# A change to a kernel

A Trainium2 kernel in Tile. Each change is traced through the code before it is run; then its result is given, and at the end why.

## The inputs

From the reference program:

~~~python
D_MODEL = 1024
BATCH = 1
SEQ = 512
DEPTH = 1
CHUNK = 64
Q_BLOCK = 128
FOX_HEADS = 8
FOX_HEAD_DIM = 64
FOX_WIDTH = FOX_HEADS * FOX_HEAD_DIM
MLSTM_HEADS = 4
MLSTM_INNER = D_MODEL
MLSTM_V_DIM = MLSTM_INNER // MLSTM_HEADS
MLSTM_QK_DIM = MLSTM_V_DIM // 2
CONV_WIDTH = 4
D_FF = -(-(8 * D_MODEL) // (3 * 256)) * 256
FOX_FORGET_BIAS = 3.0
MLSTM_FORGET_BIAS = 3.0
LN_EPS = 1e-5
IN_SPLITS = (FOX_WIDTH, FOX_WIDTH, FOX_WIDTH, FOX_HEADS,
             MLSTM_INNER, MLSTM_INNER, MLSTM_HEADS, MLSTM_HEADS, MLSTM_INNER,
             D_MODEL, D_MODEL)
D_IN = sum(IN_SPLITS)
kernel_name = "hybrid_fox_mlstm_adaln_deepnorm_block"
_first_inputs = setup_inputs
_narrow_inputs = setup_inputs
~~~

The reference program's inputs, by name, type and shape:

~~~text
x: float32 [1, 512, 1024]
c: float32 [1, 1024]
w_ada: float32 [1, 1024, 6144]
b_ada: float32 [1, 6144]
w_in: float32 [1, 1024, 6672]
b_in: float32 [1, 6672]
conv_w: float32 [1, 4, 1024]
conv_b: float32 [1, 1024]
w_mq: float32 [1, 4, 256, 128]
w_mk: float32 [1, 4, 256, 128]
mh_norm_g: float32 [1, 1024]
w_pa: float32 [1, 512, 1024]
w_pb: float32 [1, 1024, 1024]
w_out: float32 [1, 1024, 1024]
ln1_g: float32 [1, 1024]
ln1_b: float32 [1, 1024]
w_ffn_in: float32 [1, 1024, 5632]
w_ffn_down: float32 [1, 2816, 1024]
ln2_g: float32 [1, 1024]
ln2_b: float32 [1, 1024]
~~~

## The kernel

This version passes the check below. Parts that the changes do not touch are left out, as marked.

~~~python
import math
from contextlib import ExitStack
import concourse.bass as bass
import concourse.tile as tile
from concourse import bass_utils, mybir
from concourse._compat import with_exitstack
F32 = mybir.dt.float32
F32R = mybir.dt.float32r
BF16 = mybir.dt.bfloat16
AF = mybir.ActivationFunctionType
ALU = mybir.AluOpType
PSUM = bass.MemoryType.PSUM
DRAM = bass.MemoryType.DRAM
P = 128
D = 1024
S = 512
KT = 8
TB = 4
DFF = 2816
FT = DFF // P
NH = 8
MH = 4
QK_OFF = {"fq": 0, "fk": 512, "mu": 1544, "mo": 3600, "ga": 4624, "gb": 5648}
FM_BIAS = {"fq": 0, "fk": 4, "mu": 8, "mo": 16, "ga": 24, "gb": 32}
GV = 528
GVH = 264
EPS = 1e-5
# ... lines 28 to 34 stand in the diff
    out = [("start", k) for k in range(KT)]
    out += [("gv", j) for j in range(4)]
    def mu(h):
        return [("mu", 2 * h), ("mu", 2 * h + 1)]
    def mvqk(h):
        return [("mv", 2 * h), ("mv", 2 * h + 1), ("mqk", h)]
    out += mvqk(0)
    out += [("fq", 2), ("fk", 2)]
# ... lines 43 to 57 left out
    out += [("wo", k) for k in range(KT)]
    for f in range(FT):
        out += [("fg", f), ("fu", f)]
    for q in range(4):
        out += [("dn", q * 6 + j) for j in range(6)]
    return out
def chunk_width(key):
    n, i = key
    if n == "start":
        return len(START) * P
    if n == "gv":
        return 2 * GV
    if n == "mqk":
        return 512
    if n == "pa":
        return 512
    if n == "dn" and i % 6 == 5:
# ... lines 75 to 81 stand in the diff
    V, A, G, T = nc.vector, nc.scalar, nc.gpsimd, nc.tensor
    const = ctx.enter_context(tc.tile_pool(name="const", bufs=1))
    dram = ctx.enter_context(tc.tile_pool(name="dram", bufs=1, space=DRAM))
# ... lines 85 to 103 stand in the diff
    conv_b = colt[:, 120:128]
# ... lines 105 to 111 stand in the diff
    o = 0
    for key in PLAN:
        offs[key] = o
# ... lines 115 to 120 stand in the diff
        if key in (("wo", 6), ("wo", 7)):
            raw = adap.tile([P, VW], F32, tag="adaw", name=f"raw{i}", bufs=2)
        else:
            raw = stp.tile([P, CW], F32, tag="raw", name=f"raw{i}", bufs=3)
        st["dma"] = nc.sync.dma_start(raw[:, :w], wpk[offs[key]:offs[key] + P * w].rearrange("(p w) -> p w", p=P))
# ... lines 126 to 136 stand in the diff
            emit_chunk(st["n"])
            st["n"] += 1
    def get(key, ahead=AHEAD):
        prefetch(key, ahead)
        return st["tiles"].pop(key)
    def mm3(ps, lhs, rhs, first, last, pin=False):
        lh, ll = lhs
        rh, rl = rhs
        m = T.matmul(ps, lh, rh, start=first, stop=False)
        if pin:
            tc.keep_in_program_order(m)
        T.matmul(ps, lh, rl, start=False, stop=False)
        T.matmul(ps, ll, rh, start=False, stop=last)
    def split(hi, lo, src):
# ... lines 151 to 156 stand in the diff
            V.bn_stats(stt[:, h, :], src[:, h * 512:(h + 1) * 512])
        return stt
    def ln_finish(stt):
        mv = small.tile([P, 2], F32, tag="lnmv", name="lnmv")
        V.bn_aggr(mv, stt)
        rs = small.tile([P, 1], F32, tag="lnrs", name="lnrs")
        V.tensor_scalar(rs, mv[:, 1:2], EPS, None, ALU.add)
        G.tensor_tensor(rs, rs, mhalf, ALU.pow)
        return mv[:, 0:1], rs
    def nmr(mu_, rs):
        t = small.tile([P, 1], F32, tag="nmr", name="nmr")
        V.tensor_scalar(t, mu_, rs, -1.0, ALU.mult, ALU.mult)
        return t
    def after(ins, prev):
        tc.add_manual_dep(ins.ins, prev.ins.name, mybir.DependencyInfo(mybir.DependencyClass.NoSync, mybir.DependencyReason.DATA), reason="issue order")
        return ins
    def scope(**kw):
        e = ExitStack()
        return e, e.enter_context(tc.tile_pool(**kw))
    h_s, hp = scope(name="hp", bufs=1)
    hhi = hp.tile([P, KT, S], F32R, name="hhi")
    hlo = hp.tile([P, KT, S], F32R, name="hlo")
# ... lines 179 to 184 stand in the diff
    def s_tile(name):
        return ps.tile([P, S], F32, tag="s", name=name)
    def tr_tile(name):
        return ps.tile([P, S], F32, tag="tr", name=name)
    def o_tile(name):
        return ps.tile([P, S], F32, tag="o", name=name)
    rot = {"i": 0}
# ... lines 192 to 198 stand in the diff
        e = bg["e"]
        bg["e"] += 1
        pool = xs if e < 16 and e % 4 >= 2 else adap
        wt = pool.tile([P, VW], F32, tag="adaw", name=f"adaw{e}", bufs=2)[:, 0:D]
        tc.keep_in_program_order(nc.sync.dma_start(wt, wada[e]))
        return e, wt
    def ada_reduce(e, wt, pin=False):
        t = small.tile([P, 1], F32, tag="adas", name=f"adas{e}")
        r_ = V.tensor_tensor_reduce(wt, wt, cb, 1.0, 0.0, ALU.mult, ALU.add, t)
# ... lines 208 to 213 stand in the diff
    ks = {}
    qs = {}
    mup = {}
    def evac_fm(name, b, ps):
        bc = FM_BIAS[name] + b
        bias = b_in[:, bc:bc + 1]
        halves = (slice(0, 64), slice(64, 128))
        if name == "fq":
            for hh in range(2):
                own, oth = halves[hh], halves[1 - hh]
                th = fox.tile([P, S], F32R, tag=f"qh{hh}", name=f"qh{hh}_{b}")
                tl = fox.tile([P, S], F32R, tag=f"ql{hh}", name=f"ql{hh}_{b}")
                A.activation(th[own, :], ps[own, :], AF.Identity, bias=bias[own])
                V.scalar_tensor_tensor(tl[own, :], ps[own, :], bias[own], th[own, :].bitcast(F32), ALU.add, ALU.subtract)
                nc.gpsimd.dma_start(th[oth, :], th[own, :])
                nc.gpsimd.dma_start(tl[oth, :], tl[own, :])
                qs[2 * b + hh] = (th, tl)
        elif name == "fk":
            for hh in range(2):
                own, oth = halves[hh], halves[1 - hh]
                t = fox.tile([P, S], F32R, tag=f"k{hh}", name=f"k{hh}_{b}")
                A.activation(t[own, :], ps[own, :], AF.Identity, bias=bias[own])
                V.scalar_tensor_tensor(t[oth, :], ps[own, :], bias[own], t[own, :].bitcast(F32), ALU.add, ALU.subtract)
                ks[2 * b + hh] = t
        elif name == "mu":
            t = mla.tile([P, S + 3], F32, tag="mup", name=f"mup{b}", bufs=3)
            G.memset(t[:, 0:3], 0.0)
            A.activation(t[:, 3:], ps, AF.Identity, bias=b_in[:, bc:bc + 1])
            mup[b] = t
        elif name == "mo":
# ... lines 244 to 247 left out
            A.activation(t, ps, AF.Tanh, bias=halfc[:, bc:bc + 1], scale=0.5)
            V.tensor_scalar(t, t, 1.0, halfc[:, 40 + b:41 + b], ALU.add, ALU.mult)
            return t
    xs_s, xs = scope(name="xs", bufs=4)
    crow = xs.tile([1, D], F32, name="crow", bufs=1)
    nc.sync.dma_start(crow, c.rearrange("(a d) -> a d", a=1))
    xts = []
    for tb in range(TB):
        xt = xs.tile([P, D], F32, tag="xt", name=f"xt{tb}")
        tc.keep_in_program_order(nc.sync.dma_start(xt, x[tb * P:(tb + 1) * P, :]))
        xts.append(xt)
    aw = [ada_load(), ada_load()]
    tc.keep_in_program_order(nc.sync.dma_start(colt, cols))
    for hf in range(2):
        s_ = slice(hf * S, hf * S + S)
# ... lines 263 to 301 stand in the diff
    V.tensor_scalar(halfc[:, 0:40], b_in, 0.5, None, ALU.mult)
    V.tensor_scalar(halfc[:, 40:48], mh_g, 0.5, None, ALU.mult)
# ... lines 304 to 309 stand in the diff
        return hhi[:, k, sl], hlo[:, k, sl]
    def gemm_fm(name, b):
        hi, lo = get((name, b))
        if name in ("ga", "gb") and b > 1:
            for _ in range(3):
                ada_block()
        ps = acc_tile(f"{name}{b}")
        for k in range(KT):
            s_ = slice(k * P, (k + 1) * P)
            mm3(ps, (hi[:, s_], lo[:, s_]), hk(k), k == 0, k == KT - 1)
            if k in (3, KT - 1):
# ... lines 321 to 324 left out
    def fill(n):
        while n > 0 and queue:
            try:
                next(queue[0])
                n -= 1
            except StopIteration:
                queue.pop(0)
    def drain():
        fill(10 ** 6)
    gvt = [fox.tile([P, GVH], F32, tag="pT", name=f"gvt{i}") for i in range(2)]
    for i in range(2):
        after(nc.sync.dma_start(gvt[i], gvb[i * GVH:(i + 1) * GVH].partition_broadcast(P)), st["dma"])
    mvt = {0: fox.tile([P, S], F32, tag="mvt", name="mvt0", bufs=1)}
    after(nc.sync.dma_start(mvt[0], mvb[0:S].partition_broadcast(P)), st["dma"])
    gpre = fox.tile([P, TB, 16], F32, name="gpre", bufs=1)
    v = fox.tile([P, TB, 512], F32, tag="v", name="v", bufs=1)
    gvw = [get(("gv", j), ahead=0) for j in range(4)]
    gv_bank = (acc_tile, acc_tile, s_tile, s_tile, acc_tile, acc_tile, o_tile, o_tile)
    def gv_half(hf, *tbs_):
        pg = {tb: gv_bank[hf * TB + tb](f"gv{hf}{tb}") for tb in tbs_}
        for j in range(4):
            hi, lo = gvw[j]
# ... lines 347 to 350 left out
        for tb in tbs_:
# ... lines 352 to 356 left out
    for tb in range(TB):
# ... lines 358 to 363 left out
    A.activation(g1_, g1_, AF.Exp, scale=-1.0)
    gate_act = A.activation(g1_, g1_, AF.Ln, bias=1.0)
    V.scalar_tensor_tensor(lf, gpre[:, :, 0:12], 0.0, g1_, ALU.min, ALU.subtract)
    for tb in range(2, TB):
# ... lines 368 to 381 left out
    for tb in range(TB):
# ... lines 383 to 391 left out
    for tb in range(TB):
# ... lines 393 to 395 left out
    A.activation(em, em, AF.Exp, scale=-1.0)
    nM = fox.tile([4, S], F32, tag="pT", name="nM")
# ... lines 398 to 400 left out
    def conv(b):
# ... lines 402 to 407 left out
        A.activation(th, xc, AF.Tanh, scale=0.5)
# ... lines 409 to 411 left out
        hi = mla.tile([P, S], F32R, tag="uhi", name=f"uhi{b}")
        lo = mla.tile([P, S], F32R, tag="ulo", name=f"ulo{b}")
# ... lines 414 to 424 left out
        A.activation(t, gemm_done.pop((name, f)), AF.Tanh, bias=halfc[:, bc:bc + 1], scale=0.5)
# ... lines 426 to 437 left out
    def prep(h):
# ... lines 439 to 443 left out
        for tb in range(TB):
            ps = acc_tile(f"mv{h}_{tb}")
            for k in range(KT):
                hi, lo = (w0, w1)[k // 4]
                s_ = slice((k % 4) * 256, (k % 4) * 256 + 256)
# ... lines 449 to 454 left out
        hi, lo = get(("mqk", h))
        for i, dst in ((0, mq), (1, mk)):
            ps = acc_tile(f"mqk{h}_{i}")
            for k in range(2):
                s_ = slice((i * 2 + k) * P, (i * 2 + k + 1) * P)
                uh, ul = us[2 * h + k]
                mm3(ps, (hi[:, s_], lo[:, s_]), (uh, ul), k == 0, k == 1)
            t = mla.tile([P, S], F32, tag=f"qk{i}", name=f"qk{i}_{h}")
            A.copy(t, ps)
            dst[h] = t
        yield
    def fox_scores(h):
        fb = fox.tile([P, S], F32, tag="fb", name=f"fb{h}")
        nc.scalar.dma_start(fb, rowd[4 + h:5 + h, :].rearrange("a s -> (a s)").partition_broadcast(P))
        qh, ql = qs[h]
        kt = ks[h]
        Ps = []
        for qb in range(TB):
            n = (qb + 1) * P
            m = max(n, 256)
            ps = s_tile(f"fs{h}_{qb}")
            T.matmul(ps[:, :m], qh[:, qb * P:n], kt[:, :m], start=True, stop=False)
            T.matmul(ps[:, :m], ql[:, qb * P:n], kt[:, :m], start=False, stop=False)
            T.matmul(ps[:, qb * P:n], identb, maskb, start=False, stop=True)
            L = fox.tile([P, n], F32, tag=f"L{qb}", name=f"L{h}_{qb}")
            mx = small.tile([P, 1], F32, tag="mx", name=f"mx{h}_{qb}")
            V.tensor_tensor_reduce(L, ps[:, :n], fb[:, :n], -0.125, 3.0e38, ALU.add, ALU.min, mx)
            sm = small.tile([P, 1], F32, tag="sm", name=f"sm{h}_{qb}")
            A.activation(L, L, AF.Exp, bias=mx, scale=-1.0, accum_out=sm)
            V.reciprocal(sm, sm)
# ... lines 485 to 524 stand in the diff
    hm = hmp.tile([P, KT, S], F32, name="hm")
    mlb_s, mlb = scope(name="mlb", bufs=2, side="right")
    mvt[1] = mlb.tile([P, S], F32, tag="mvt", name="mvt1", bufs=1)
    nc.sync.dma_start(mvt[1], mvb[S:D].partition_broadcast(P))
    SSC = 0.25 * 128 ** -0.5
    def ml_scores(h):
        nb = mlb.tile([P, S], F32, tag="nb", name=f"nb{h}")
        nc.scalar.dma_start(nb, rowd[h:h + 1, :].rearrange("a s -> (a s)").partition_broadcast(P))
        Ws = []
        for j in range(TB):
            n = S - j * P
            E = mlb.tile([P, n], F32, tag="E", name=f"E{h}_{j}")
            A.activation(E, nb[:, j * P:], AF.Exp, bias=gc[:, j, h:h + 1])
            G.affine_select(out=E[:, 0:P], in_=E[:, 0:P], pattern=[[1, P]], compare_op=ALU.is_ge, fill=0.0, base=0, channel_multiplier=-1)
            ps = s_tile(f"ms{h}_{j}")
            T.matmul(ps[:, :n], mk[h][:, j * P:(j + 1) * P], mq[h][:, j * P:], start=True, stop=True)
            V.scalar_tensor_tensor(E, ps[:, :n], SSC, E, ALU.mult, ALU.mult)
            Eh = mlb.tile([P, n], F32R, tag=f"Eh{j}", name=f"Eh{h}_{j}")
            El = mlb.tile([P, n], F32R, tag=f"El{j}", name=f"El{h}_{j}")
            split(Eh, El, E)
            Ws.append((Eh, El))
        return Ws
    def ml_num(h, tb, Ws):
        po = o_tile(f"mn{h}_{tb}")
        for j in range(tb + 1):
            s_ = slice((tb - j) * P, (tb - j + 1) * P)
            mm3(po[:, 0:258], [w[:, s_] for w in Ws[j]], [t[:, j, :] for t in vx[h]], j == 0, j == tb)
        stt = small.tile([P, 6], F32, tag="mst", name=f"mst{h}_{tb}")
        V.bn_stats(stt, po[:, 0:256])
        mv = small.tile([P, 2], F32, tag="mmv", name=f"mmv{h}_{tb}")
        V.bn_aggr(mv, stt)
# ... lines 556 to 569 left out
    for h in range(MH):
        while h not in mk:
# ... lines 572 to 576 left out
        for tb in range(TB):
            fill(1)
            nxt = ml_num(h, tb + 1, Ws) if tb + 1 < TB else None
# ... lines 580 to 586 left out
        for i in range(2):
            b = 2 * h + i
            V.tensor_tensor(hm[:, b, :], tr[i], mot.pop(b), ALU.mult)
    drain()
    mlb_s.close()
    hml_s, hml = scope(name="hml", bufs=1, side="right")
    hmhi = [hml.tile([P, S], F32R, name=f"hmhi{b}") for b in range(KT)]
    hmlo = [hml.tile([P, S], F32R, name=f"hmlo{b}") for b in range(KT)]
    for b in range(KT):
        split(hmhi[b], hmlo[b], hm[:, b, :])
    def pb_block(f):
        pb = s_tile(f"pb{f}")
        hi, lo = get(("pb", f))
        for k in range(KT):
            s_ = slice(k * P, (k + 1) * P)
            mm3(pb, (hi[:, s_], lo[:, s_]), (hmhi[k], hmlo[k]), k == 0, k == KT - 1)
        tb_ = tbs.pop(f)
        V.scalar_tensor_tensor(tb_, tb_, 1.0, pb, ALU.add, ALU.mult)
        yt = tb_ if f > 0 else hml.tile([P, S], F32, tag="gb", name="y0", bufs=2)
        V.tensor_tensor(yt, tb_, tas.pop(f), ALU.add)
        return yt
    for f in range(KT):
# ... lines 609 to 611 left out
        pa = s_tile(f"pa{f}")
        hi, lo = get(("pa", f))
        for k in range(4):
            s_ = slice(k * P, (k + 1) * P)
            mm3(pa, (hi[:, s_], lo[:, s_]), (atthi[:, k, :], attlo[:, k, :]), k == 0, k == 3)
        V.scalar_tensor_tensor(tas[f], tas[f], 1.0, pa, ALU.add, ALU.mult)
        if f > 0:
            yt = pb_block(f - 1)
# ... lines 620 to 625 stand in the diff
    split(yhi[:, KT - 1, :], ylo[:, KT - 1, :], pb_block(KT - 1))
    while bg["e"] < 48:
        ada_block()
    V.tensor_scalar(sc2p, mods[:, 24:32], 1.0, None, ALU.add)
    V.tensor_scalar(mods[:, 16:24], mods[:, 16:24], 0.5, None, ALU.mult)
    grow = dram.tile([2, 8, P], F32, name="grow")
    for i, c0 in ((0, 16), (1, 40)):
        pg = tr_tile(f"pg{i}")
        T.transpose(pg[0:8, 0:P], mods[:, c0:c0 + 8], ident)
        gt = small.tile([8, P], F32, tag="gt", name=f"gt{i}", bufs=1)
        V.tensor_copy(gt, pg[0:8, 0:P])
        nc.sync.dma_start(grow[i], gt)
    hml_s.close()
    hm_s.close()
    mix_s.close()
    x1_s, x1p = scope(name="x1p", bufs=1, side="right")
    xz = [x1p.tile([P, D], F32, name=f"xz{tb}") for tb in range(TB)]
# ... lines 643 to 648 stand in the diff
    ws = [get(("wo", k), ahead=0) for k in range(4)]
    nc.sync.dma_start(g1b, grow[0].rearrange("a b -> (a b)").partition_broadcast(P))
    nc.sync.dma_start(xz[0], x[0:P, :])
    ws += [get(("wo", k), ahead=0) for k in range(4, KT)]
    after(nc.sync.dma_start(l1g, lnp[0].partition_broadcast(P)), st["dma"])
    after(nc.sync.dma_start(l1b, lnp[1].partition_broadcast(P)), st["dma"])
    for tb in range(1, TB):
        after(nc.sync.dma_start(xz[tb], x[tb * P:(tb + 1) * P, :]), st["dma"])
    zst = [small.tile([P, 2, 6], F32, tag="zst", name=f"zst{tb}") for tb in range(TB)]
    def resid1(tb, half, ps):
        s_ = slice(half * S, half * S + S)
        t = lnq.tile([P, S], F32, tag="zt", name=f"zt{half}{tb}", bufs=2)
        V.tensor_tensor(t, ps, g1b[:, s_], ALU.mult)
        V.scalar_tensor_tensor(xz[tb][:, s_], xz[tb][:, s_], ALPHA, t, ALU.mult, ALU.add)
        V.bn_stats(zst[tb][:, half, :], xz[tb][:, s_])
    def wo_mm(ps, half, k, tb, first, last, pin):
        hi, lo = ws[k]
        s_ = slice(half * S, half * S + S)
        ts_ = slice(tb * P, (tb + 1) * P)
        mm3(ps, (yhi[:, k, ts_], ylo[:, k, ts_]), (hi[:, s_], lo[:, s_]), first, last, pin)
    wops, seen = {}, {}
    def wo_seg(half, tb, ks_):
        if (half, tb) not in wops:
            wops[(half, tb)] = acc2(f"wo{half}{tb}")
        for k in ks_:
            n = seen.get((half, tb), 0)
            wo_mm(wops[(half, tb)], half, k, tb, n == 0, n == KT - 1, k == ks_[0])
            seen[(half, tb)] = n + 1
    xhs = {}
    def ln1_a(tb):
        mu_, rs = ln_finish(zst[tb])
        V.scalar_tensor_tensor(xz[tb], xz[tb], mu_, l1g, ALU.subtract, ALU.mult)
        V.scalar_tensor_tensor(xz[tb], xz[tb], rs, l1b, ALU.mult, ALU.add)
        mu_, rs = ln_finish(ln_stats(xz[tb]))
        xh = lnq.tile([P, D], F32, tag="xh", name=f"xh{tb}")
        A.activation(xh, xz[tb], AF.Identity, bias=nmr(mu_, rs), scale=rs)
        xhs[tb] = xh
# ... lines 686 to 692 stand in the diff
                T.transpose(pt[:, i * P:(i + 1) * P], xh[:, (g * 4 + i) * P:(g * 4 + i + 1) * P], ident)
            for i in range(4):
                d = g * 4 + i
                s_ = slice(i * P, (i + 1) * P)
                sh, sc = mods[:, 32 + d:33 + d], sc2p[:, d:d + 1]
                A.activation(h32[:, d, :] if tb < TB - 1 else hhi[:, d, ts_], pt[:, s_], AF.Identity, bias=sh, scale=sc)
                if tb == TB - 1:
# ... lines 700 to 708 stand in the diff
    wo_seg(0, 1, lo4)
    wo_seg(0, 0, hi4)
    resid1(0, 0, wops[(0, 0)])
    wo_seg(1, 0, hi4)
    resid1(0, 1, wops[(1, 0)])
    ln1_a(0)
    wo_seg(0, 1, hi4)
    resid1(1, 0, wops[(0, 1)])
    wo_seg(1, 1, all8)
    resid1(1, 1, wops[(1, 1)])
    ln1_a(1)
    wo_seg(0, 2, all8)
    resid1(2, 0, wops[(0, 2)])
    ln1_b(0)
    wo_seg(1, 2, all8)
    resid1(2, 1, wops[(1, 2)])
    ln1_a(2)
    wo_seg(0, 3, lo4)
    ln1_b(1)
    wo_seg(1, 3, lo4)
    NF0 = 3
    first = []
    for k, key in enumerate((("fg", 2), ("fu", 2))):
        st["resident"][key] = tuple(lnq.tile([P, D], F32R, tag=f"wr{n}{4 + k}", name=f"f{n}{k}") for n in ("h", "l"))
    for f in range(NF0):
        with tc.high_priority():
            w_ = get(("fg", f), ahead=0), get(("fu", f), ahead=0)
        first.append((*w_, acc2(f"fg{f}"), acc2(f"fu{f}")))
    wo_seg(0, 3, hi4)
    resid1(3, 0, wops[(0, 3)])
    wo_seg(1, 3, hi4)
    resid1(3, 1, wops[(1, 3)])
    ln1_a(3)
    def ffn_mm(ps, w, sl, pin=False, ks_=range(KT)):
        hi, lo = w
# ... lines 744 to 791 stand in the diff
        s_ = slice((k % 4) * 256, (k % 4) * 256 + 256)
        ts_ = slice(tb * P, (tb + 1) * P)
# ... lines 794 to 800 stand in the diff
    for q in range(4):
        pss = [acc2(f"dn{q}{tb}") for tb in range(TB)]
        kl = FT if q < 3 else 8
# ... lines 804 to 809 stand in the diff
            ws = [get(("dn", q * 6 + j), ahead=0) for j in range(2, 6)]
        for tb in range(TB):
            for k in range(kl, FT):
                dn_mm(pss[tb], k, tb, ws[k // 4 - 2])
            resid2(tb, q, pss[tb])
            if q < 3:
                continue
            mu_, rs = ln_finish(dst_[tb])
            for hf in range(2):
                s_ = slice(hf * S, hf * S + S)
                V.scalar_tensor_tensor(xz[tb][:, s_], xz[tb][:, s_], mu_, l2g[:, s_], ALU.subtract, ALU.mult)
                V.scalar_tensor_tensor(xz[tb][:, s_], xz[tb][:, s_], rs, l2b[:, s_], ALU.mult, ALU.add)
                nc.sync.dma_start(out[tb * P:(tb + 1) * P, s_], xz[tb][:, s_])
    f_s.close()
    a_s.close()
    x1_s.close()
def _layout(inp):
# ... lines 827 to 836 left out
    def chunk(key):
        n, i = key
        if n == "start":
            return np.concatenate([w_in[i * P:(i + 1) * P, QK_OFF[m] + b * P:QK_OFF[m] + (b + 1) * P] for m, b in START], axis=1)
        if n == "gv":
            return rows(wgv, 2 * i, 2 * i + 2, 0, GV)
        if n in QK_OFF:
            return fm(w_in, QK_OFF[n] + i * P)
        if n == "mv":
            c0 = 2568 + (i // 2) * 256
            return rows(w_in, (i % 2) * 4, (i % 2) * 4 + 4, c0, c0 + 256)
        if n == "mqk":
            return np.concatenate([fm(f["w_mq"][i], 0), fm(f["w_mk"][i], 0)], axis=1)
        if n == "pa":
            return fm(f["w_pa"], i * P)
        if n == "pb":
            return fm(f["w_pb"], i * P)
        if n == "wo":
            return rows(f["w_out"], i, i + 1, 0, D)
        if n == "fg":
            return fm(f["w_ffn_in"], i * P)
        if n == "fu":
            return fm(f["w_ffn_in"], DFF + i * P)
        q, j = divmod(i, 6)
        return rows(f["w_ffn_down"], 4 * j, min(4 * j + 4, FT), q * 256, q * 256 + 256)
    parts = []
    for key in PLAN:
# ... lines 864 to 866 left out
    wpk = np.concatenate(parts)
    order = [b for k in range(8) for b in (8 + k, k)] + list(range(16, 24)) + list(range(32, 40)) + list(range(24, 32)) + list(range(40, 48))
# ... lines 869 to 882 left out
def kernel(**inputs):
# ... lines 884 to 888 left out
    for name in _INS:
        a = np.ascontiguousarray(laid[name])
        arrays[f"in_{name}_dram"] = a
        args.append(nc.dram_tensor(f"in_{name}_dram", a.shape, mybir.dt.from_np(a.dtype), kind="ExternalInput").ap())
    args.append(nc.dram_tensor("out_0_dram", (S, D), F32, kind="ExternalOutput").ap())
# ... lines 894 to 897 left out
~~~

## The check

Each version is built for the chip and then run in the instruction-level simulator with its race detector on. The run must end, and the outputs must be finite and agree with the reference within bounds. A version can fail by a data race, a semaphore race, a deadlock, NaN or inf, wrong values, a read of memory that it has not written, or a refusal by the build. The simulator fills memory that was never written with NaN and refuses most reads of bytes that still belong to an earlier tile. Tile gives a tile its slot at its first write; tiles of one tag take their slots in the order in which the code first writes them, while other ready work may be reordered; a deadlock over slots is found when the kernel is built.

## Change 1, to the kernel above

~~~diff
--- before.py
+++ after.py
@@ -28,7 +28,7 @@
 ALPHA = 2.0 ** 0.25
 NEG = -1.0e30
 CW = 1056
-WW = 1064
+CS = 1088
 VW = TB * 258
 START = [("mu", 0), ("mu", 1), ("fq", 0), ("fk", 0), ("fq", 1), ("fk", 1)]
 def plan():
@@ -75,7 +75,8 @@
         return 512
     return 1024
 PLAN = plan()
-POOL_LO = [("start", k) for k in range(KT)] + [("fg", 0), ("fu", 0), ("fg", 1), ("fu", 1)]
+POOL_LO = [("start", 0)]
+LATE_LO = [(n, f) for f in range(3) for n in ("fg", "fu")]
 @with_exitstack
 def block_kernel(ctx, tc, x, c, wada, wpk, cols, gvb, mvb, lnp, out):
     nc = tc.nc
@@ -85,19 +86,12 @@
     ident = const.tile([P, P], F32, name="ident")
     G.memset(ident, 0.0)
     G.affine_select(out=ident, in_=ident, pattern=[[-1, P]], compare_op=ALU.not_equal, fill=1.0, base=0, channel_multiplier=1)
-    tri = const.tile([P, P], F32, name="tri")
-    G.memset(tri, 1.0)
-    G.affine_select(out=tri, in_=tri, pattern=[[1, P]], compare_op=ALU.is_ge, fill=0.0, base=0, channel_multiplier=-1)
     ones = const.tile([P, P], F32, name="ones")
     G.memset(ones, 1.0)
-    identb = const.tile([P, P], BF16, name="identb")
-    G.tensor_copy(identb, ident)
-    maskb = const.tile([P, P], BF16, name="maskb")
-    G.memset(maskb, 0.0)
-    G.affine_select(out=maskb, in_=maskb, pattern=[[-1, P]], compare_op=ALU.is_ge, fill=NEG, base=0, channel_multiplier=1)
     mhalf = const.tile([P, 1], F32, name="mhalf")
     G.memset(mhalf, -0.5)
     colt = const.tile([P, cols.shape[1]], F32, name="colt")
+    const.tile([P, 32], F32, name="padC")
     b_ada = colt[:, 0:48]
     b_in = colt[:, 48:88]
     conv_w = colt[:, 88:120]
@@ -105,7 +99,6 @@
     mh_g = colt[:, 128:136]
     halfc = const.tile([P, 48], F32, name="halfc")
     mods = const.tile([P, 48], F32, name="mods")
-    sc1p = const.tile([P, 8], F32, name="sc1p")
     sc2p = const.tile([P, 8], F32, name="sc2p")
     stp = ctx.enter_context(tc.tile_pool(name="stp", bufs=4))
     offs = {}
@@ -115,6 +108,10 @@
         o += P * chunk_width(key)
     st = {"n": 0, "tiles": {}, "resident": {}}
     AHEAD = 3
+    def w_off(key):
+        if key[0] in ("gv", "mv") or key in (("fg", 0), ("fu", 0), ("fg", 1), ("fu", 1)):
+            return 0
+        return 16
     def emit_chunk(i):
         key = PLAN[i]
         w = chunk_width(key)
@@ -126,11 +123,18 @@
         if key in st["resident"]:
             hi, lo = st["resident"][key]
         else:
-            hi = stp.tile([P, WW], F32R, tag="whi", name=f"whi{i}")
-            lo = stp.tile([P, WW], F32R, tag="wlo", name=f"wlo{i}")
+            hi, lo = (stp.tile([P, CS], F32R, tag=t_, name=f"{t_}{i}")[:, w_off(key):w_off(key) + w] for t_ in ("whi", "wlo"))
         st["hi"] = A.copy(hi[:, :w], raw[:, :w])
-        (G if key in POOL_LO else V).tensor_tensor(lo[:, :w], raw[:, :w], hi[:, :w].bitcast(F32), ALU.subtract)
+        if key in LATE_LO:
+            late.append((lo[:, :w], raw[:, :w], hi[:, :w]))
+        else:
+            (G if key in POOL_LO else V).tensor_tensor(lo[:, :w], raw[:, :w], hi[:, :w].bitcast(F32), ALU.subtract)
         st["tiles"][key] = (hi, lo)
+    late = []
+    def late_lo(n):
+        for _ in range(n):
+            lo, raw, hi = late.pop(0)
+            V.tensor_tensor(lo, raw, hi.bitcast(F32), ALU.subtract)
     def prefetch(key, ahead):
         i = PLAN.index(key)
         while st["n"] < min(len(PLAN), i + 1 + ahead):
@@ -151,6 +155,7 @@
         A.copy(hi, src)
         V.tensor_tensor(lo, src, hi.bitcast(F32), ALU.subtract)
     small = ctx.enter_context(tc.tile_pool(name="small", bufs=4))
+    small.tile([P, 32], F32, name="padS", bufs=1)
     def ln_stats(src):
         stt = small.tile([P, 2, 6], F32, tag="lnst", name="lnst")
         for h in range(2):
@@ -179,6 +184,7 @@
     mix_s, mix = scope(name="mix", bufs=1, side="right")
     atthi = mix.tile([P, 4, S], F32R, name="atthi")
     attlo = mix.tile([P, 4, S], F32R, name="attlo")
+    mix.tile([P, 16], F32, name="padM")
     ps = ctx.enter_context(tc.tile_pool(name="ps", bufs=2, space=PSUM))
     def acc_tile(name):
         return ps.tile([P, S], F32, tag="acc", name=name)
@@ -192,7 +198,7 @@
     def acc2(name):
         rot["i"] += 1
         return (acc_tile, s_tile, o_tile)[rot["i"] % 3](name)
-    cb = const.tile([P, D], F32, name="cb")
+    cb = mix.tile([P, D], F32, name="cb")
     bg = {"e": 0}
     ada_s, adap = scope(name="ada", bufs=2)
     def ada_load():
@@ -208,6 +214,12 @@
         if pin:
             tc.keep_in_program_order(r_)
         V.tensor_tensor(mods[:, e:e + 1], t, b_ada[:, e:e + 1], ALU.add)
+    def ada_pair(*loads):
+        t = small.tile([P, 2], F32, tag="adap", name=f"adap{loads[0][0]}", bufs=2)
+        for j, (_, wt) in enumerate(loads):
+            V.tensor_tensor_reduce(wt, wt, cb, 1.0, 0.0, ALU.mult, ALU.add, t[:, j:j + 1])
+        e = loads[0][0]
+        V.tensor_tensor(mods[:, e:e + 2], t, b_ada[:, e:e + 2], ALU.add)
     def ada_block():
         if bg["e"] < 48:
             ada_reduce(*ada_load())
@@ -263,39 +275,38 @@
         pc = tr_tile(f"pc{hf}")
         T.matmul(pc, ones[0:1, :], crow[:, s_], start=True, stop=True)
         A.activation(cb[:, s_], pc, AF.Silu)
+    G.tensor_scalar(b_ada[:, 0:16:2], b_ada[:, 0:16:2], 1.0, None, ALU.add)
     for tb in range(TB):
         xt = xts[tb]
-        mu_, rs = ln_finish(ln_stats(xt))
-        if tb == 3:
-            ada_reduce(*aw[0], True)
-        if tb == 1:
-            V.tensor_scalar(xt, xt, mu_, rs, ALU.subtract, ALU.mult)
-        else:
-            tc.keep_in_program_order(A.activation(xt, xt, AF.Identity, bias=nmr(mu_, rs), scale=rs))
-    ada_reduce(*aw[1], True)
+        mv = small.tile([P, 2], F32, tag="lnmv", name=f"xmv{tb}")
+        V.bn_aggr(mv, ln_stats(xt))
+        rs = small.tile([P, 1], F32, tag="lnrs", name=f"xrs{tb}")
+        G.tensor_scalar(rs, mv[:, 1:2], EPS, None, ALU.add)
+        pw = G.tensor_tensor(rs, rs, mhalf, ALU.pow)
+        nm = small.tile([P, 1], F32, tag="nmr", name=f"xnm{tb}")
+        G.tensor_scalar(nm, mv[:, 0:1], rs, -1.0, ALU.mult, ALU.mult)
+        tc.keep_in_program_order(A.activation(xt, xt, AF.Identity, bias=nm, scale=rs))
     accs = [(acc_tile, s_tile, o_tile)[i // 2](f"st_{n}{b}") for i, (n, b) in enumerate(START)]
     def xtr(k):
         pt = tr_tile(f"xtr{k}")
         for tb in range(TB):
             T.transpose(pt[:, tb * P:(tb + 1) * P], xts[tb][:, k * P:(k + 1) * P], ident)
         return pt
+    ada_pair(*aw)
     pts = [xtr(0)]
     for k in range(KT):
         if k > 0:
-            ada_block()
-            ada_block()
+            ada_pair(ada_load(), ada_load())
         hi, lo = get(("start", k), ahead=0)
         if k + 1 < KT:
             pts.append(xtr(k + 1))
         pt = pts[k]
-        V.tensor_scalar(sc1p[:, k:k + 1], mods[:, 2 * k:2 * k + 1], 1.0, None, ALU.add)
-        A.activation(hhi[:, k, :], pt, AF.Identity, bias=mods[:, 2 * k + 1:2 * k + 2], scale=sc1p[:, k:k + 1])
+        sc, sh = mods[:, 2 * k:2 * k + 1], mods[:, 2 * k + 1:2 * k + 2]
+        A.activation(hhi[:, k, :], pt, AF.Identity, bias=sh, scale=sc)
         ht = xs.tile([P, S], F32, tag="ht", name=f"ht{k}", bufs=2)
-        ht0 = A.activation(ht, pt, AF.Identity, bias=mods[:, 2 * k + 1:2 * k + 2], scale=sc1p[:, k:k + 1])
+        A.activation(ht, pt, AF.Identity, bias=sh, scale=sc)
         V.tensor_tensor(hlo[:, k, :], ht, hhi[:, k, :].bitcast(F32), ALU.subtract)
         prefetch(("start", k), 1 if k < KT - 1 else 3)
-        if k == 0:
-            after(st["hi"], ht0)
         for i in range(len(START)):
             s_ = slice(i * P, (i + 1) * P)
             mm3(accs[i], (hi[:, s_], lo[:, s_]), (hhi[:, k, :], hlo[:, k, :]), k == 0, k == KT - 1)
@@ -304,6 +315,14 @@
     xs_s.close()
     mla_s, mla = scope(name="mla", bufs=2)
     fox_s, fox = scope(name="fox", bufs=2, side="right")
+    tri = fox.tile([P, P], F32, name="tri", bufs=1)
+    G.memset(tri, 1.0)
+    G.affine_select(out=tri, in_=tri, pattern=[[1, P]], compare_op=ALU.is_ge, fill=0.0, base=0, channel_multiplier=-1)
+    identb = fox.tile([P, P], BF16, name="identb", bufs=1)
+    G.tensor_copy(identb, ident)
+    maskb = fox.tile([P, P], BF16, name="maskb", bufs=1)
+    G.memset(maskb, 0.0)
+    G.affine_select(out=maskb, in_=maskb, pattern=[[-1, P]], compare_op=ALU.is_ge, fill=NEG, base=0, channel_multiplier=1)
     for i, (n, b) in enumerate(START):
         evac_fm(n, b, accs[i])
     def hk(k, sl=slice(0, S)):
@@ -485,40 +504,41 @@
             A.activation(L, L, AF.Copy, scale=sm)
             Ps.append(L)
         return Ps
-    def fox_out(h, Ps, po):
-        hh = h % 2
+    def fox_out(p, Ps, po):
         for kb in range(TB):
             n = S - kb * P
-            pt = tr_tile(f"ft{h}_{kb}")
-            for qb in range(kb, TB):
-                T.transpose(pt[:, (qb - kb) * P:(qb - kb + 1) * P], Ps[qb][:, kb * P:(kb + 1) * P], ident)
-            pT = fox.tile([P, S], F32, tag="pT", name=f"pT{h}_{kb}")
-            A.copy(pT[:, :n], pt[:, :n])
-            if kb == 1:
+            pTs = {}
+            for hh in (1, 0):
+                h = 2 * p + hh
+                pt = tr_tile(f"ft{h}_{kb}")
+                for qb in range(kb, TB):
+                    T.transpose(pt[:, (qb - kb) * P:(qb - kb + 1) * P], Ps[hh][qb][:, kb * P:(kb + 1) * P], ident)
+                pT = fox.tile([P, S], F32, tag="pT", name=f"pT{h}_{kb}")
+                A.copy(pT[:, :n], pt[:, :n])
+                pTs[hh] = pT
+            if kb in (0, 2):
                 fill(1)
-            T.matmul(po[hh * 64:(hh + 1) * 64, kb * P:S], v[:, kb, h * 64:(h + 1) * 64], pT[:, :n], start=kb == 0, stop=kb == TB - 1)
+            for hh in range(2):
+                h = 2 * p + hh
+                m = T.matmul(po[hh * 64:(hh + 1) * 64, kb * P:S], v[:, kb, h * 64:(h + 1) * 64], pTs[hh][:, :n], start=kb == 0, stop=kb == TB - 1)
+                if hh:
+                    tc.keep_in_program_order(m)
     mot = {}
     queue += [prep_u(0), prep(0), fm_unit("fq", 2), fm_unit("fk", 2), prep_u(1), prep(1)]
     queue += [fm_unit("fq", 3), fm_unit("fk", 3), prep_u(2), fm_unit("mo", 0), fm_unit("mo", 1), fm_unit("mu", 6), fm_unit("mu", 7)]
     fill(2)
-    pend = fox_scores(0)
-    po = None
-    for h in range(NH):
+    for p in range(NH // 2):
+        Ps = []
+        for h in (2 * p, 2 * p + 1):
+            while h not in ks:
+                fill(1)
+            Ps.append(fox_scores(h))
+            fill(1)
         fill(1)
-        nxt = None
-        if h + 1 < NH:
-            while h + 1 not in ks:
-                fill(1)
-            nxt = fox_scores(h + 1)
-        fill(1)
-        if h % 2 == 0:
-            po = o_tile(f"fo{h}")
-        fox_out(h, pend, po)
-        if h % 2:
-            p = h // 2
-            A.copy(atthi[:, p, :], po)
-            V.tensor_tensor(attlo[:, p, :], po, atthi[:, p, :].bitcast(F32), ALU.subtract)
-        pend = nxt
+        po = o_tile(f"fo{p}")
+        fox_out(p, Ps, po)
+        A.copy(atthi[:, p, :], po)
+        V.tensor_tensor(attlo[:, p, :], po, atthi[:, p, :].bitcast(F32), ALU.subtract)
     drain()
     fox_s.close()
     hm_s, hmp = scope(name="hmp", bufs=1, side="right")
@@ -620,6 +640,7 @@
             if f == 1:
                 mla_s.close()
                 y_s, yp = scope(name="yp", bufs=1)
+                yp.tile([P, 48], F32, name="padY")
                 yhi = yp.tile([P, KT, S], F32R, name="yhi")
                 ylo = yp.tile([P, KT, S], F32R, name="ylo")
             split(yhi[:, f - 1, :], ylo[:, f - 1, :], yt)
@@ -643,6 +664,7 @@
     ln_s, lnq = scope(name="lnq", bufs=1, side="right")
     for k in range(4, KT):
         st["resident"][("wo", k)] = tuple(lnq.tile([P, D], F32R, tag=f"wr{n}{k}", name=f"wo{n}{k}") for n in ("h", "l"))
+    lnq.tile([P, 16], F32, name="padL")
     g1b = lnq.tile([P, D], F32, name="g1b")
     l1g = lnq.tile([P, D], F32, name="l1g")
     l1b = lnq.tile([P, D], F32, name="l1b")
@@ -686,7 +708,8 @@
     def ln1_b(tb):
         xh = xhs.pop(tb)
         ts_ = slice(tb * P, (tb + 1) * P)
-        h32 = lnq.tile([P, KT, P], F32, tag="h32", name=f"h32{tb}")
+        h32 = lnq.tile([P, KT, P], F32, tag="h32", name=f"h32{tb}", bufs=3)
+        h32s[tb] = h32
         for g in range(2):
             pt = tr_tile(f"h2t{tb}{g}")
             for i in range(4):
@@ -700,9 +723,24 @@
                     V.tensor_scalar(h32[:, d, :], pt[:, s_], sc, sh, ALU.mult, ALU.add)
             if tb == TB - 1:
                 ds_ = slice(g * 4, g * 4 + 4)
-                V.tensor_tensor(hlo[:, ds_, ts_], h32[:, ds_, :], hhi[:, ds_, ts_].bitcast(F32), ALU.subtract)
+                st["hlo3"] = V.tensor_tensor(hlo[:, ds_, ts_], h32[:, ds_, :], hhi[:, ds_, ts_].bitcast(F32), ALU.subtract)
         if tb < TB - 1:
             split(hhi[:, :, ts_], hlo[:, :, ts_], h32)
+    h32s = {}
+    def build_t(a, b):
+        ts_ = slice(a * P, (a + 1) * P)
+        b11, b21 = h32s[a][:, 0:4, :], h32s[a][:, 4:8, :]
+        b12, b22 = h32s[b][:, 0:4, :], h32s[b][:, 4:8, :]
+        tt = [stp.tile([P, CW], F32, tag="raw", name=f"tt{i}_{a}", bufs=3) for i in range(2)]
+        t = [tt[i // 2][:, (i % 2) * S:(i % 2) * S + S].rearrange("p (k t) -> p k t", k=4) for i in range(4)]
+        t0 = V.tensor_tensor(t[0], b11, b12, ALU.subtract)
+        after(t0, st["hlo3"])
+        V.scalar_tensor_tensor(t[1], b22, -1.0, t[0], ALU.mult, ALU.subtract)
+        V.tensor_tensor(t[2], b22, b12, ALU.subtract)
+        V.scalar_tensor_tensor(t[3], b21, -1.0, t[1], ALU.mult, ALU.subtract)
+        for i in range(4):
+            A.copy(thi[:, i, :, ts_], t[i])
+            V.tensor_tensor(tlo[:, i, :, ts_], t[i], thi[:, i, :, ts_].bitcast(F32), ALU.subtract)
     lo4, hi4, all8 = range(4), range(4, KT), range(KT)
     wo_seg(0, 0, lo4)
     wo_seg(1, 0, lo4)
@@ -744,48 +782,150 @@
         for k in ks_:
             s_ = slice(k * P, (k + 1) * P)
             mm3(ps[:, sl], (hi[:, s_], lo[:, s_]), hk(k, sl), k == 0, k == KT - 1, pin and k == ks_[0])
-    for f, (wg, wu, pg, pu) in enumerate(first):
-        ffn_mm(pg, wg, slice(0, 256), True, lo4)
-        if f == 2:
-            ln1_b(3)
-        ffn_mm(pg, wg, slice(0, 256), True, hi4)
-        ffn_mm(pu, wu, slice(0, 256), True)
-        if f == 0:
-            ln1_b(2)
+    y_s.close()
+    ada_s.close()
+    tp_s, tp = scope(name="tp", bufs=1)
+    thi = tp.tile([P, 4, 4, 256], F32R, name="thi")
+    tlo = tp.tile([P, 4, 4, 256], F32R, name="tlo")
+    raws = {}
+    def chunk(n, f, half):
+        o_ = offs[(n, f)]
+        return wpk[o_:o_ + P * D].rearrange("(p w) -> p w", p=P)[:, half * S:half * S + S]
+    def load_pair(f):
+        if f >= FT:
+            return
+        g = stp.tile([P, CW], F32, tag="raw", name=f"rawg{f}", bufs=3)[:, 0:D]
+        nc.sync.dma_start(g, wpk[offs[("fg", f)]:offs[("fg", f)] + P * D].rearrange("(p w) -> p w", p=P))
+        w = tp.tile([P, 3 * S], F32, tag="raw", name=f"raws{f}", bufs=2)
+        s1, s3, u2 = (w[:, i * S:(i + 1) * S] for i in range(3))
+        for d in (s1, s3):
+            nc.sync.dma_start(d, chunk("fu", f, 0))
+        nc.sync.dma_start(u2, chunk("fu", f, 1))
+        nc.gpsimd.dma_start(s1, chunk("fu", f, 1), accum_op=ALU.add)
+        nc.gpsimd.dma_start(s3, chunk("fg", f, 0), accum_op=ALU.add)
+        raws[f] = (g, w)
+    def ffn_pass(f, i):
+        for w, p_ in ((first[f][0], first[f][2]), (first[f][1], first[f][3])):
+            for k in range(KT):
+                m = T.matmul(p_[:, 0:256], w[i // 2][:, k * P:(k + 1) * P], hk(k, slice(0, 256))[i % 2], start=i == 0 and k == 0, stop=i == 2 and k == KT - 1)
+                if k == 0:
+                    tc.keep_in_program_order(m)
+    ffn_pass(0, 0)
+    ffn_pass(1, 0)
+    late_lo(2)
+    ffn_pass(0, 1)
+    ln1_b(2)
+    ffn_pass(1, 1)
+    late_lo(2)
+    ffn_pass(0, 2)
+    ffn_pass(2, 0)
+    ffn_pass(1, 2)
+    ln1_b(3)
+    late_lo(2)
+    ffn_pass(2, 1)
+    ffn_pass(2, 2)
+    build_t(0, 2)
+    build_t(1, 3)
+    load_pair(NF0)
+    load_pair(NF0 + 1)
     for wg, wu, pg, pu in first:
         ffn_mm(pg, wg, slice(256, 512))
         ffn_mm(pu, wu, slice(256, 512))
     ln_s.close()
-    y_s.close()
-    ada_s.close()
+    NHI = NF0
     a_s, ap_ = scope(name="ap", bufs=1, side="right")
-    ahi = [ap_.tile([P, S], F32R, name=f"ahi{f}") for f in range(FT)]
-    alo = [ap_.tile([P, S], F32R, name=f"alo{f}") for f in range(FT)]
+    ahi, alo = ([ap_.tile([P, S], F32R, name=f"a{n}{f}") for f in range(NHI)] for n in ("h", "l"))
+    ap_.tile([P, 32], F32, name="padA")
+    af = {f: ap_.tile([P, S], F32, name=f"af{f}") for f in range(NHI, FT)}
     ft_s, ftp = scope(name="ftp", bufs=2)
-    def ffn_out(f, pg, pu):
-        t = ftp.tile([P, S], F32, tag="sg", name=f"sg{f}")
+    for f, (_, _, pg, pu) in enumerate(first):
+        t = ftp.tile([P, 7, 256], F32, tag="r", name=f"at{f}", bufs=1).rearrange("p a t -> p (a t)")[:, 0:S]
         A.activation(t, pg, AF.Silu)
         V.tensor_tensor(t, t, pu, ALU.mult)
         split(ahi[f], alo[f], t)
-    for f, (_, _, pg, pu) in enumerate(first):
-        ffn_out(f, pg, pu)
+    HB = 256
+    def unit_src(f, u):
+        g, w = raws[f]
+        if u == "g":
+            return g
+        if u == "s13":
+            return w[:, 0:D]
+        if u == "u2":
+            return w[:, D:]
+        t = ftp.tile([P, D], F32, tag="s24", name=f"s24_{f}", bufs=1)
+        V.tensor_tensor(t[:, 0:S], w[:, 0:S], g[:, 0:S], ALU.add)
+        V.tensor_tensor(t[:, S:], t[:, 0:S], g[:, S:], ALU.add)
+        return t
+    order = []
     for f in range(NF0, FT):
-        wg = get(("fg", f))
-        pg = acc2(f"fg{f}")
-        ffn_mm(pg, wg, slice(0, S))
-        wu = get(("fu", f))
-        pu = acc2(f"fu{f}")
-        ffn_mm(pu, wu, slice(0, S))
-        ffn_out(f, pg, pu)
+        three = [(f, "g"), (f, "s13"), (f, "s24")]
+        order += ([] if (f - NF0) % 2 else three) + [(f, "u2")] + (three if (f - NF0) % 2 else [])
+    made, un = {}, {"n": 0, "tile": 0, "t": None}
+    def make_units(tile):
+        while un["n"] < len(order):
+            f, u = order[un["n"]]
+            second = u == "u2" and (f - NF0) % 2 == 1
+            if not second and un["tile"] > tile + 3:
+                return
+            un["n"] += 1
+            if not second:
+                un["t"] = [stp.tile([P, CS], F32R, tag=t_, name=f"{t_}u{un['n']}") for t_ in ("whi", "wlo")]
+                un["tile"] += 1
+            s_ = slice(S, D) if second else slice(0, S if u == "u2" else D)
+            hi, lo = (t_[:, s_] for t_ in un["t"])
+            split(hi, lo, unit_src(f, u))
+            made[(f, u)] = (hi, lo, un["tile"] - 1)
+    def prod(f, u, half, b, ps):
+        if (f, u) not in made:
+            make_units(un["tile"] - 3)
+        hi, lo, tile = made[(f, u)]
+        make_units(tile)
+        for k in range(4):
+            s_ = slice(half * S + k * P, half * S + (k + 1) * P)
+            if b[0] == "t":
+                r = [t_[:, int(b[1]) - 1, k, :] for t_ in (thi, tlo)]
+            else:
+                kk, ts_ = (int(b[1]) - 1) * 4 + k, slice((int(b[2]) - 1) * HB, int(b[2]) * HB)
+                r = hk(kk, ts_)
+            mm3(ps, (hi[:, s_], lo[:, s_]), r, k == 0, k == 3, k == 0)
+    for f in range(NF0, FT):
+        b1, b26, b57, b34 = s_tile(f"p1_{f}"), acc_tile(f"p26_{f}"), o_tile(f"p57_{f}"), tr_tile(f"p34_{f}")
+        h1, h2 = slice(0, HB), slice(HB, S)
+        r = ftp.tile([P, 7, HB], F32, tag="r", name=f"r{f}", bufs=1)
+        p1 = ftp.tile([P, 1, HB], F32, tag="p1", name=f"p1s{f}")
+        prods = {"g": [(0, "b11", b1[:, h1]), (1, "b21", b26[:, h1])],
+                 "s13": [(0, "t1", b57[:, h1]), (1, "t3", b57[:, h2])],
+                 "s24": [(0, "t2", b26[:, h2]), (1, "b22", b34[:, h1])],
+                 "u2": [(0, "t4", b34[:, h2])]}
+        def two(ps):
+            return ps.rearrange("p (a t) -> p a t", a=2)
+        for u in ("g", "s13", "s24", "u2") if (f - NF0) % 2 == 0 else ("u2", "g", "s13", "s24"):
+            for half, b, ps_ in prods[u]:
+                prod(f, u, half, b, ps_)
+                if b == "b11":
+                    A.copy(p1[:, 0, :], ps_)
+        V.tensor_tensor(r[:, 0:3:2, :], two(b26), p1.to_broadcast([P, 2, HB]), ALU.add)
+        V.tensor_tensor(r[:, 3:5, :], two(b57), r[:, 2:3, :].to_broadcast([P, 2, HB]), ALU.add)
+        V.tensor_tensor(r[:, 1:6:4, :], two(b34), r[:, 3:5, :], ALU.add)
+        V.tensor_tensor(r[:, 6, :], b57[:, h1], r[:, 4, :], ALU.add)
+        A.activation(r[:, 0:2, :], r[:, 0:2, :], AF.Silu)
+        V.scalar_tensor_tensor(two(af[f]), r[:, 5:7, :], -1.0, r[:, 0:2, :], ALU.mult, ALU.mult)
+        load_pair(f + 2)
+    st["n"] = PLAN.index(("dn", 0))
+    prefetch(("dn", 0), AHEAD)
     ft_s.close()
+    tp_s.close()
     h_s.close()
     f_s, fin = scope(name="fin", bufs=1)
+    fin.tile([P, 48], F32, name="padF")
     g2b = fin.tile([P, D], F32, name="g2b")
     l2g = fin.tile([P, D], F32, name="l2g")
     l2b = fin.tile([P, D], F32, name="l2b")
     nc.sync.dma_start(g2b, grow[1].rearrange("a b -> (a b)").partition_broadcast(P))
     nc.sync.dma_start(l2g, lnp[2].partition_broadcast(P))
     nc.sync.dma_start(l2b, lnp[3].partition_broadcast(P))
+    for n, l in (("h", ahi), ("l", alo)):
+        l += [fin.tile([P, S], F32R, name=f"a{n}{f}") for f in range(NHI, FT)]
     dst_ = [fin.tile([P, 4, 6], F32, name=f"dst{tb}") for tb in range(TB)]
     def dn_mm(ps, k, tb, w):
         hi, lo = w
@@ -794,7 +934,7 @@
         mm3(ps[:, 0:256], (ahi[k][:, ts_], alo[k][:, ts_]), (hi[:, s_], lo[:, s_]), k == 0, k == FT - 1)
     def resid2(tb, q, ps):
         s_ = slice(q * 256, q * 256 + 256)
-        t = fin.tile([P, 256], F32, tag="zt", name=f"dzt{q}{tb}", bufs=4)
+        t = fin.tile([P, 256], F32, tag="zt", name=f"dzt{q}{tb}", bufs=2)
         V.tensor_tensor(t, ps[:, 0:256], g2b[:, s_], ALU.mult)
         V.scalar_tensor_tensor(xz[tb][:, s_], xz[tb][:, s_], ALPHA, t, ALU.mult, ALU.add)
         V.bn_stats(dst_[tb][:, q, :], xz[tb][:, s_])
@@ -804,6 +944,9 @@
         for k in range(kl):
             if k % 4 == 0:
                 w = get(("dn", q * 6 + k // 4))
+            if q == 0:
+                for f in (range(NHI, 8) if k == 0 else range(k + 7, min(k + 8, FT))):
+                    split(ahi[f], alo[f], af[f])
             for tb in range(TB):
                 dn_mm(pss[tb], k, tb, w)
         if q == 3:
~~~

### Trace

1. The diff, hunk by hunk.
   - Constants: `WW` becomes `CS = 1088`; `POOL_LO` shrinks; `LATE_LO` names fg/fu 0..2.
   - Const pool: `tri`, `identb` and `maskb` move to `fox`, `sc1p` goes, `cb` moves to `mix`, and pad tiles appear.
   - `emit_chunk`: whi/wlo are sliced by `w_off`, and lo is deferred to `late_lo`.
   - adaLN: `ada_pair`, 1.0 added to the even columns of `b_ada`, and LN statistics moved to GpSimd.
   - Fox: heads run in pairs, with two heads accumulating into one `po`.
   - LN1: `h32` gets `bufs=3`, `h32s` keeps the tiles, and `build_t` makes T blocks through stp "raw".
   - FFN: three passes for f<3, then seven products per f, with accumulating DMAs in `load_pair`.
   - Down projection: `af` is split into `fin` tiles, and `zt` drops to two bufs.

2. Weight slices. Does `w_off(key) + w` stay in 1088? gv has w = 2·528 = 1056 at offset 0; fg2, fu2, wo and dn have at most 1024 at offset 16, ending at 1040. Every reader indexes below w, so no unwritten column is touched.

3. The `sc1p` removal. `order` alternates 8+k and k, so even columns of `mods` are scales. `G.tensor_scalar(b_ada[:, 0:16:2], b_ada[:, 0:16:2], 1.0, None, ALU.add)` is emitted before `ada_pair(*aw)`, which adds `b_ada[:, e:e + 2]`. The scale is therefore already 1+s when `scale=sc` reads it. For k=0, `mods[:, 0:2]` is written by `ada_pair(*aw)`; for k=7, the pair e=14,15 is written in that trip. Loads alternate in twos between `adap` and `xs`, each with two slots. All operands are SBUF, so GpSimd may take them.

4. Fox pairs. Two heads hold `L{qb}`, two slots per tag, and the next pair's scores are emitted after `fox_out`. Do two open groups in one `po` bank clear each other's bits? Head 0 writes partitions 0–63 and head 1 writes 64–127, which are different quadrants; the Trainium skill's PSUM page says groups in different quadrants of a bank are independent. Two pT slots serve exactly `pTs[1]` and `pTs[0]`. The bodies of the `fill` units are left out; nothing printed contradicts this.

5. `late_lo` and raw. Stp raw has three slots for six chunks (fg0, fu0, fg1, fu1, fg2, fu2). The fourth raw (fu1) waits for fg0's raw, whose last reader is the first deferred subtraction. Does that subtraction wait on anything later? It needs hi and raw of fg0 and a wlo slot freed by the wo0 matmuls, all earlier. `ffn_pass(1, 0)` needs fu1's hi but does not feed the subtraction. VectorE can run it as soon as it is ready, so there is no cycle here.

6. The algebra. With A21 = −u0 and A22 = −u1: `s1` = u0+u1 = −S1, `s3` = u0+g0 = S3, `s24` halves are −S2 and S4. In `build_t`, t[0] = b11−b12 = −T1, t[1] = −T2, t[2] = T3, t[3] = T4. Products P1, P2, P5, P7, P6, P3 come out positive, and u2·t4 = −P4. Then r0 = C11, r2 = U2, r3 = U4, r4 = U3, r1 = C12, r5 = C21, r6 = C22. The last two are the negated up half, and `-1.0` restores the sign. The values are right.

7. Units and banks. Trip f=3: tile 0 is g; `make_units(0)` makes tiles 1–3 and f4's u2 in tile 3's second half, with raws[4] already loaded. f=4's g is tile 4, which permits tile 7 = g5, and raws[5] was loaded at the end of trip 3. f=21 ends on a lone u2. Four slots match the look-ahead of three. In each bank the two halves are separate groups, one closed before the next starts; `start` clears bits and not data, so the earlier half survives. Each VectorE add has one PSUM tensor.

8. Down projection. At k=0 the splits cover f=3..7, and at k=1..14 they cover f=8..21, always ahead of `dn_mm(k)`.

9. Space near the end, in bytes: stp 47488, const about 2144, small about 2240 in printed tags, fin 92736, ap 51328, x1p 16384, giving about 212320 against about 212,800. That is under, with some small tags unseen. In the tp phase: stp, const and small 51872, x1p 16384, lnq with three h32 about 65600, h 32768, tp 45056, giving about 211680. Also under; a refusal for space is possible but not shown.

10. `h32`. The tag now has `bufs=3`, and `ln1_b` runs for tb = 0, 1, 2, 3, so four tiles share three slots. Does h32_3 get written at all? For the last block the activation goes to `hhi`, but `V.tensor_scalar(h32[:, d, :], pt[:, s_], sc, sh, ALU.mult, ALU.add)` writes h32_3. So h32_3 needs the first slot freed.

11. Who last reads h32_0? `split` in `ln1_b(0)`, and then `build_t(0, 2)`, through `b11, b21 = h32s[a][:, 0:4, :], h32s[a][:, 4:8, :]`: t0 reads b11 and t[3] reads b21. Release waits on all accessors, so h32_0 is held until `build_t(0, 2)` has run. Could h32_1 or h32_2 free a slot instead? h32_1 is read by `build_t(1, 3)` and h32_2 by `build_t(0, 2)` (b12, b22), both emitted after `ln1_b(3)`. No slot is free without `build_t`.

12. Can the scheduler pull `build_t(0, 2)` ahead of `ln1_b(3)`? Its data needs only h32_0, h32_2 and raw slots, so it could, except for `after(t0, st["hlo3"])`. `st["hlo3"]` is the VectorE subtraction that reads `h32[:, ds_, :]` of h32_3. The ring: h32_3's write needs a slot; the slots wait on reads in `build_t`; t0 waits on hlo3; hlo3 reads h32_3. `build_t(1, 3)` carries the same edge, and it reads h32_3 itself. Every route to a slot passes through hlo3, so the cycle holds on every schedule.

13. Weighing. The slot cycle on tag "h32" is certain and is found while the kernel is built. The space margin is only a possibility, and the arithmetic of the new FFN closed. The forecast is a deadlock: h32_3 cannot get a slot until `build_t` has read h32_0, and `build_t` is ordered behind hlo3.

Verdict before the run: it deadlocks (chance of passing: 5 in 100).

### Result

The version deadlocked.

~~~text
DeadlockException: Deadlock detected!
Tile raws5_5599 (needed by I-5600, InstDMACopy from kernel.py::802) is waiting for a slot of tag 'raw' of pool 'tp' (bufs=2); all of that tag's slots are held by raws3_5258, raws4_5266.
Tile h323_5165 (needed by I-5172, InstTensorScalarPtr from kernel.py::723) is waiting for a slot of tag 'h32' of pool 'lnq' (bufs=3); all of that tag's slots are held by h320_4818, h321_4900, h322_5078.
If the tiles on a line above must be live at the same time, raise bufs= for their tag or give some of them another tag.
  line 1037, in kernel: with tile.TileContext(nc, schedule_with_timeline_sim=True) as tc:
~~~

## Trying a fix

Steps 10 to 12 found this fault: `h323_5165` is h32_3, and `h320_4818`, `h321_4900`, `h322_5078` are its three holders. Waiting `raws5_5599` is downstream, behind `raws3_5258` and `raws4_5266`. `build_t(0, 2)` must precede `ln1_b(3)`, without its edge; a fourth slot costs 4096 bytes.

~~~diff
--- before.py
+++ after.py
@@ -735,5 +735,6 @@
         t = [tt[i // 2][:, (i % 2) * S:(i % 2) * S + S].rearrange("p (k t) -> p k t", k=4) for i in range(4)]
         t0 = V.tensor_tensor(t[0], b11, b12, ALU.subtract)
-        after(t0, st["hlo3"])
+        if b == TB - 1:
+            after(t0, st["hlo3"])
         V.scalar_tensor_tensor(t[1], b22, -1.0, t[0], ALU.mult, ALU.subtract)
         V.tensor_tensor(t[2], b22, b12, ALU.subtract)
@@ -821,9 +822,9 @@
     ffn_pass(2, 0)
     ffn_pass(1, 2)
+    late_lo(2)
+    build_t(0, 2)
     ln1_b(3)
-    late_lo(2)
     ffn_pass(2, 1)
     ffn_pass(2, 2)
-    build_t(0, 2)
     build_t(1, 3)
     load_pair(NF0)
~~~

`build_t(0, 2)` now needs only h32_0, h32_2 and raw slots released by the deferred subtractions emitted before it, so that call frees a slot for h32_3. `build_t(1, 3)` keeps its edge, which follows its own data. No tile or byte is added. The later FFN, whose slot order recounts cleanly, remains the risk of a second fault that the deadlock hid. Chance of passing: 80 in 100.

The patched version passed the check.

The run confirms that the ring is gone and that no second fault stops this check; the two moved calls, `late_lo(2)` and `build_t(0, 2)`, and the dropped edge were not tested apart, and nothing ran on a chip. It cures the fault. It gives up the order that kept `build_t(0, 2)` behind hlo3: the first write of h32_3 still waits for reads in that call, and those reads no longer wait for hlo3. As an order of the calls in the code, "must precede" is too strong: dropping that edge alone may do, untested. "needs only" omits the `tp` space for `thi` and `tlo`.

## Why change 1 failed

The rule comes from the code and the message: tiles that must be live together need that many slots, and where they need not be, at least one slot must be held by a tile none of whose accessors, readers or writers, is ordered behind the tile that waits for it. In the patched version `build_t(0, 2)` releases such a slot, while `build_t(1, 3)` may still read h32_3. In the earlier kernel nothing read an `h32` after its own `ln1_b`, so each tile could hand on its slot without waiting for a later one.

On a chip. The build stops while the instructions are being ordered, so no program exists and nothing reaches a chip.

The trace in hindsight. Steps 10 to 12 decided it, and they hold, save that "Its data needs only h32_0, h32_2 and raw slots" in step 12 omits the same `tp` space; the reads that free h32_0 do not need that space. Step 2 is false where it says "fg2, fu2, wo and dn have at most 1024 at offset 16": fg 2, fu 2 and wo 4 to 7 are in `st["resident"]`, so they take lnq tiles at offset 0, 1024 wide. Step 1 is loose where it says "LN statistics moved to GpSimd": `bn_stats` and `bn_aggr` stay on VectorE, and what moves is the `EPS` add and the product that makes `nm`. The space doubt of step 9 is settled for the patched version, which was built and adds no tile. The FFN algebra of step 6 holds when it is worked again from the printed lines, and the patched version's values agree with the reference. Step 4 rested on `fill` bodies that are left out.

To carry over. When later code begins to read tiles of a rotating tag, count all the tiles live at once against `bufs`. Then check whether anything, such as data, a wait for another slot or a manual order edge, makes a reader or writer of every holder wait for the very tile that lacks a slot.
